# A change to a kernel

A Trainium2 kernel in Tile. Each change is traced through the code before it is run; then its result is given, and at the end why.

## The inputs

From the reference program:

~~~python
D_MODEL = 1024
BATCH = 1
SEQ = 512
DEPTH = 2
MIX_WIDTH = D_MODEL
ATTN_WIDTH = MIX_WIDTH // 2
POOL_WIDTH = MIX_WIDTH - ATTN_WIDTH
HEAD_DIM = 64
N_HEADS = ATTN_WIDTH // HEAD_DIM
N_KV_HEADS = 2
GROUP = N_HEADS // N_KV_HEADS
KV_WIDTH = N_KV_HEADS * HEAD_DIM
WINDOW = 128
BLOCK = 128
ROT_DIM = HEAD_DIM // 4
ROPE_THETA = 500000.0
POOL_WINDOWS = (2, 4, 8, 16)
N_POOL_GROUPS = len(POOL_WINDOWS)
POOL_GROUP_WIDTH = POOL_WIDTH // N_POOL_GROUPS
IN_WIDTH = ATTN_WIDTH + 2 * KV_WIDTH + POOL_WIDTH
D_FF = ((int(np.ceil(8 * D_MODEL / 3)) + 255) // 256) * 256
N_MOD = 6
EPS = 1e-6
NEG_INF = -1e30
DEPTH_2 = 1
HG_HEADS = 8
HG_DK = 128
HG_DV = D_MODEL // HG_HEADS
HG_DIM_K = HG_HEADS * HG_DK
HG_DIM_V = HG_HEADS * HG_DV
RET_HEADS = 4
RET_DK = 256
RET_DV = 256
RET_DIM_K = RET_HEADS * RET_DK
RET_DIM_V = RET_HEADS * RET_DV
ROPE_BASE = 10000.0
MAX_POS_OFFSET = 4096
CHUNK = 64
N_GROUPS = 4
EXPERTS_PER_GROUP = 8
N_EXPERTS = N_GROUPS * EXPERTS_PER_GROUP
def setup_inputs(seed=0):
    out = dict(first_inputs(seed))
    for name, value in second_inputs(seed + 1).items():
        if name != "x":
            out[name + "_2"] = value
    return out
def setup_inputs(seed=0):
    import zlib
    import numpy as np
    out = dict(_drawn_inputs(seed))
    spreads = {}
    factors = {'sinks': 2.987, 'b_group_2': 4.411, 'b_router_2': 2.768}
    for name, (base, spread) in spreads.items():
        noise = np.random.default_rng([zlib.crc32(name.encode()), seed]).standard_normal(out[name].shape)
        drawn = base * np.exp(spread * noise) if base else spread * noise
        out[name] = __import__('jax').numpy.asarray(drawn.astype(out[name].dtype))
    for name, factor in factors.items():
        out[name] = (out[name] * factor).astype(out[name].dtype)
    return out
~~~

## The kernel

This version passes the check below. Parts that the changes do not touch are left out, as marked.

~~~python
import math
from contextlib import ExitStack, contextmanager
import numpy as np
import concourse.bacc as bacc
import concourse.bass as bass
import concourse.tile as tile
from concourse import mybir
from concourse.bass_utils import run_bass_kernel_spmd
F32 = mybir.dt.float32
F32R = mybir.dt.float32r
BF16 = mybir.dt.bfloat16
I32 = mybir.dt.int32
U32 = mybir.dt.uint32
AF = mybir.ActivationFunctionType
OP = mybir.AluOpType
AX = mybir.AxisListType
PSUM = bass.MemoryType.PSUM
S = 512
D = 1024
KB = 8
# ... lines 21 to 25 left out
KE = 3
# ... lines 27 to 34 left out
def consts():
# ... lines 36 to 38 left out
    col = np.zeros((128, 1), np.float32)
# ... lines 40 to 58 left out
    return np.ascontiguousarray(np.concatenate([CONSTS[n] for n in CONST_COLS], axis=1))
class K:
# ... lines 61 to 63 left out
        self.sp = ctx.enter_context(tc.tile_pool(name="small", bufs=1))
# ... lines 65 to 70 left out
    def phase(self, name, side="left", **tags):
        with self.tc.tile_pool(name=name, bufs=1, side=side, reuse_waits="tile") as pool:
            for t, b in tags.items():
                self.tags[t] = (pool, b)
            old, self.ph = getattr(self, "ph", None), pool
            yield
            self.ph = old
            for t in tags:
                del self.tags[t]
    def blk(self, tag, dt=F32, name="b", shape=(128, 512)):
        self.n += 1
        pool, bufs = self.tags[tag]
        return pool.tile(list(shape), dt, tag=tag, bufs=bufs, name=f"{name}{self.n}")
# ... lines 84 to 86 left out
    def ps(self, name="ps", tag="acc"):
        self.n += 1
        return self.pp.tile([128, 512], F32, tag=tag, bufs=self.PS[tag], name=f"{name}{self.n}")
    def small(self, shape, tag, dt=F32, bufs=2):
        self.n += 1
        return self.sp.tile(shape, dt, tag=tag, bufs=bufs, name=f"{tag}{self.n}")
    def raw(self):
        return self.blk("raw", F32, "raw", (128, 2048))
    def split_into(self, hi, lo, src, parts=1, low=None):
        nc = self.nc
        low = low or nc.vector
        w = src.shape[-1] // parts
        for i in range(parts):
            s = slice(i * w, (i + 1) * w)
# ... lines 101 to 106 stand in the diff
        r = self.raw()
        for dst, src in aps(r):
# ... lines 109 to 116 stand in the diff
                lv = lo.rearrange("p (k h c) -> p k h c", k=nk, h=2)
            else:
                rv = r[:, :nk * 256].rearrange("p (k b c) -> p b k c", k=nk, b=2)[:, b]
                hv = hi.rearrange("p (k c) -> p k c", k=nk)
                lv = lo.rearrange("p (k c) -> p k c", k=nk)
            n = nk // self.parts
            for k in (slice(i, i + n) for i in range(0, nk, n)):
                nc.scalar.activation(hv[:, k], rv[:, k], AF.Copy)
# ... lines 125 to 146 left out
        self.ident = self.c["ident"]
# ... lines 148 to 150 left out
        nc.vector.tensor_scalar(self.rot, self.ident, 0.0, None, op0=OP.mult)
# ... lines 152 to 158 left out
    def vecs(self, name, rows, defer=False):
# ... lines 160 to 176 left out
    def sincos(self, pos, inv, nm, tag="U"):
# ... lines 178 to 183 left out
        nc.sync.dma_start(pi, bass.AP(tensor=pos.tensor, offset=pos.offset, ap=[[0, 128], [1, 512]]))
# ... lines 185 to 198 left out
    def load_x(self, gs=(0, 1), sq=None):
# ... lines 200 to 202 left out
        for g in gs:
# ... lines 204 to 206 left out
            for b in range(2 if sq is not None else 0):
                for i in range(2):
                    nc.scalar.activation(self.blk("U", F32, "sq"), r[:, b * 1024 + i * 512:b * 1024 + i * 512 + 512], AF.Square,
                                         accum_out=sq[:, 2 * g + b, i:i + 1])
# ... lines 211 to 222 left out
    def mod_steps(self, l, c0, n, bias, out, after, pe=True):
        nc, A = self.nc, self.A
        st = {}
# ... lines 226 to 261 left out
    def mod_groups(self, v, mod, gs):
        nc, A = self.nc, self.A
        def group(g):
            p = self.ps("mod", "mod")
            src = A["ada_w"][0].rearrange("(k p) (h n) -> p k h n", p=128, n=D)[:, :, 0:2, g * 256:g * 256 + 256]
# ... lines 267 to 298 left out
        p = self.ps("st", "t")
# ... lines 300 to 340 left out
        S, B, C = (a[:, hs] for a in self.acc)
        w = hs.stop - hs.start
        tmp = lambda n: self.blk("TL" if n == "xf" else "TH", F32, n)[:, :w]
# ... lines 344 to 354 left out
        nc.scalar.activation(d, F, AF.Square, scale=gg[:, m:m + 1])
# ... lines 356 to 359 left out
        hs = slice(h * 256, h * 256 + 256)
# ... lines 361 to 401 left out
    def gemm_cols(self, W, H, nk, mcols, out, half=None, ks=None):
        wh, wl = W[mcols]
        hs = slice(0, 512) if half is None else slice(half * 256, half * 256 + 256)
# ... lines 405 to 445 left out
    def std_slab(self, src, k0, nk, c0, ncol=256):
# ... lines 447 to 453 left out
        nc.scalar.activation(t, p, AF.Identity, bias=bias)
# ... lines 455 to 485 left out
        hi, lo = MX[4 + g] = self.pair("G")
        nc.scalar.activation(hi, p, AF.Copy, scale=sc)
        nc.vector.scalar_tensor_tensor(lo, p, sc, hi.bitcast(F32), op0=OP.mult, op1=OP.subtract)
        yield
    def attend(self, l, b0, q, kp, vp, MX, fill):
# ... lines 491 to 501 left out
        for i in range(N + 4):
# ... lines 503 to 546 left out
            if a:
# ... lines 548 to 551 left out
                nm = a["nm"] = self.small([128, 2], "nm", bufs=4)
# ... lines 553 to 566 left out
                        nc.gpsimd.tensor_tensor(v, v, sm[:, 1:2].to_broadcast([128, b["nk"]]), op=OP.mult)
# ... lines 568 to 581 left out
        W = self.std_slab(w_in, 0, 8, 512)
# ... lines 583 to 586 left out
    def layer(self, l, P, v, H, nxt, W=None):
# ... lines 588 to 603 left out
        def part(W, i, p, half=None, ks=None):
            self.gemm_cols(W, H, 8, i, p, half=half, ks=ks)
        W, W0 = W or self.in_slabs(l)
# ... lines 607 to 616 left out
        for nm, lst in (("k", kp), ("v", vp)):
# ... lines 618 to 625 left out
        part(W, 0, pst[0], half=1, ks=late)
# ... lines 627 to 629 left out
        W1 = self.q_slab(w_in, 1)
        self.low = ()
        part(W, 1, pst[1], half=1, ks=late)
        next(rk)
        tv = evac(pst[1], 53, "TA")
        part(W0, 0, pst[2], half=1, ks=late)
# ... lines 636 to 646 left out
        part(W0, 1, pst[3], half=1, ks=late)
# ... lines 648 to 667 left out
        part(Wu[0], 0, pu[0], ks=range(0, 4))
# ... lines 669 to 699 left out
        W = []
# ... lines 701 to 705 left out
        H = self.out_phase(W, MX, 8, None, True, P["gg_m"], P["gs_f"], P["sh_f"])
        F = None
        k0 = 0
        for nk in (6, 8, 8):
            G = []
            for j in range(k0 // 2, (k0 + nk) // 2):
# ... lines 712 to 719 left out
                pgu = [(self.ps("pg"), self.ps("pu")) for b in range(2)]
# ... lines 721 to 726 left out
                for b in range(2):
                    h, ks = (1, range(KE, 8)) if j == 0 else (None, range(8))
# ... lines 729 to 743 left out
    def out_phase(self, slabs, G, nk, F, final, gg, gs=None, sh=None):
# ... lines 745 to 750 left out
        H = None
        for m, h in order:
# ... lines 753 to 756 left out
            hs = slice(0, 512) if h is None else slice(h * 256, h * 256 + 256)
            if F is None:
                nc.scalar.activation(newF[m][:, hs], p[:, hs], AF.Copy)
            else:
                nc.vector.tensor_tensor(newF[m][:, hs], newF[m][:, hs], p[:, hs], op=OP.add)
            if final:
                self.stats(newF[m][:, hs], m, hs, gg, gs is not None)
                if m == 7:
                    H = H or self.newH()
# ... lines 766 to 772 stand in the diff
        self.nsink = []
        for l in range(2):
            t = self.ph.tile([128, 8], F32, name=f"sink{l}")
            s = A["sinks"][l]
            nc.sync.dma_start(t, bass.AP(tensor=s.tensor, offset=s.offset, ap=[[0, 128], [1, 8]]))
            nc.vector.tensor_scalar(t, t, -1.0, None, op0=OP.mult)
            self.nsink.append(t)
    def block1(self):
# ... lines 781 to 783 left out
        P0, st = self.mod_params(0, v0)
# ... lines 785 to 789 left out
        H = self.newH()
        for g, f in enumerate(st[0]):
            f()
            if g == WG:
                W = self.in_slabs(0)
# ... lines 795 to 799 left out
        H = self.layer(0, P0, v0, H, (P1["gs_m"], P1["sh_m"]), W)
# ... lines 801 to 804 left out
ALPHA = 2.0 ** 0.25
# ... lines 806 to 811 left out
    return np.ascontiguousarray(np.concatenate(m, axis=1).astype(np.float32))
# ... lines 813 to 824 left out
class K2(K):
    B2 = dict(O=16, M=8)
    HG = dict(KS=2, QP=2, X=2, Y=2, TA=1, TB=2, TH=2, TL=2, AD=1, q=2, T=2, sg=2)
    RT = dict(QK=8, V=4, A=8, sg=2, T=5, D=1)
    def half_slab(self, src, c0):
        nc = self.nc
        r = self.raw()
        nc.sync.dma_start(r[:, :1024].rearrange("p (k m) -> p k m", k=8),
                          src.rearrange("(k p) m -> p k m", p=128)[:, :, c0:c0 + 128])
# ... lines 834 to 841 stand in the diff
        nc.sync.dma_start(r.rearrange("p (k m) -> p k m", k=8),
                          src.rearrange("(k p) m -> p k m", p=128)[:, :, c0:c0 + 256])
        rv = r.rearrange("p (k m b) -> p b k m", k=8, b=2)
        out = []
        for b in range(2):
            hi, lo = self.pair_w(1024)
            hv, lv = (w.rearrange("p (k m) -> p k m", k=8) for w in (hi, lo))
            nc.scalar.activation(hv, rv[:, b], AF.Copy)
            nc.vector.tensor_tensor(lv, rv[:, b], hv.bitcast(F32), op=OP.subtract)
# ... lines 851 to 880 left out
    def head_norm(self, po, sg, g, n, O):
# ... lines 882 to 889 left out
        st, r = self.ps("st", tag="t"), sq[0]
        nc.tensor.matmul(st, lhsT=self.ones[:, 0:1].to_broadcast([128, 128]), rhs=r, start=True, stop=True)
        nc.scalar.activation(r, st, AF.Sqrt, bias=self.eps, scale=1.0 / n)
# ... lines 893 to 901 left out
        nc.scalar.activation(out, p, AF.Tanh, scale=0.5)
# ... lines 903 to 925 left out
        return bass.AP(tensor=t.tensor, offset=t.offset, ap=[list(t.ap[0]), [2 * h, n // (2 * h)], [n + h, 2], [1, h]])
# ... lines 927 to 929 left out
        return bass.AP(tensor=t.tensor, offset=t.offset + seg * m + 1,
                       ap=[list(t.ap[0]), [2, m // 2], [m - 1, 2], [0, h]])
    def hg_head(self, j, KS, QP, TOT, q, V, sg, gcol, O):
        nc = self.nc
        vc = slice((j % 2) * 128, (j % 2) * 128 + 128)
        def copies(h):
            X, Y = self.blk("X", F32, "X"), self.blk("Y", F32, "Y")
# ... lines 937 to 939 left out
        def update(h, TOT):
# ... lines 941 to 948 left out
            src = bass.AP(tensor=TOT.tensor, offset=TOT.offset, ap=[list(TOT.ap[0]), [2, 3 * m // 2], [1, 2]])
# ... lines 950 to 953 left out
        X, Y = copies(1)
# ... lines 955 to 964 left out
        for li, h in enumerate(LEVELS):
# ... lines 966 to 970 left out
            if h < 64:
                X, Y = copies(2 * h)
# ... lines 973 to 1008 left out
    def hgrn(self, H, O, v2):
# ... lines 1010 to 1012 left out
        V = None
        self.pace = 2.25
        for j in range(8):
# ... lines 1016 to 1037 left out
            if j % 2 == 0:
                W = self.full_slab(w, O_HI + c0)
                V = self.pair_v("M")
# ... lines 1041 to 1048 left out
    def branch(self, H, O, wb, og, M, first, MH=None):
        nc, A = self.nc, self.A
        G = {}
        def gates(j):
            W = self.std_slab(A["w_in_2"], 0, 8, og + 256 * j)
# ... lines 1054 to 1061 left out
        for j in range(4):
            if j + ahead < 4:
                gates(j + ahead)
            W = self.std_slab(wb, 0, 8, 256 * j)
# ... lines 1066 to 1110 left out
    def retention(self, H, O, v2):
        nc, A = self.nc, self.A
        w = A["w_in_2"]
        for j in range(4):
# ... lines 1115 to 1119 left out
            for off in (O_RQ, O_RK):
                W = self.eo_slab(w, off + c0)
# ... lines 1122 to 1126 left out
            AP = [self.pair("A") for _ in range(4)]
            self.side.append(self.ret_scores(pairs[0], pairs[1], Dt, AP))
            self.pace = 4
            W = self.full_slab(w, O_RV + c0)
            V = self.pair_v("V")
            self.gemm_tok(H, W, V)
            W = self.std_slab(w, 0, 8, O_RG + c0)
# ... lines 1134 to 1142 left out
    def mixer(self, H):
# ... lines 1144 to 1146 left out
        with self.phase("b2", side="right", **self.B2):
# ... lines 1148 to 1150 left out
            with self.phase("hg", side="right", **self.HG):
# ... lines 1152 to 1156 left out
                M = self.branch(H, O, A["w_branch_hg_2"], O_GA, None, True)
# ... lines 1158 to 1170 left out
DRAM = bass.MemoryType.DRAM
NE = 32
NX = 32
NL = 40
OOB = 8192.0
NS = 2
SOLO, HALF = 4, 20
UNITS = [(r, 1) for r in range(SOLO)] + [(r, 2) for r in range(SOLO, HALF, 2)] + [(r, 4) for r in range(HALF, NE, 4)]
# ... lines 1179 to 1193 stand in the diff
    return np.ascontiguousarray(np.concatenate([iota, tri, v, p, row, order[:, None]], axis=1).astype(np.float32))
class K3(K2):
    def router_setup(self):
        nc, A = self.nc, self.A
        T = lambda name, *s: self.mxp.tile([128, *s], F32, name=name)
        r = lambda n: A[n].rearrange("(m p) -> m p", p=128)
        self.ph = self.mxp
        gb = self.vecs("lnv", [(8, [(0, 128, r("ln1_g_2"))]), (8, [(0, 128, r("ln1_b_2"))])])
        wr, self.gw = T("wr", KB, NL), T("gw", KB, NL)
# ... lines 1203 to 1216 left out
        rows = self.small([1, 2 * NL], "srow", bufs=1)
# ... lines 1218 to 1237 left out
    def mix_out(self, H, MH):
        nc, A = self.nc, self.A
        W = [self.std_slab(A["w_out_2"], 0, 8, 256 * j) for j in range(4)]
        self.XU = self.keep.tile([128, 4, D], F32, name="xu")
        self.st = self.keep.tile([128, 4, 5, 6], F32, name="bn1")
# ... lines 1243 to 1255 left out
    def logits(self):
        nc, v = self.nc, self.nc.vector
        T = lambda name, *s: self.ph.tile([128, *s], F32, name=name)
# ... lines 1259 to 1269 left out
        L = T("L", 4, NL)
# ... lines 1271 to 1285 left out
    def route(self, L):
        nc, v = self.nc, self.nc.vector
        T = lambda name, *s, dt=F32: self.ph.tile([128, *s], dt, name=name)
        iota, val = self.cm[:, 0:128], self.cm[:, 256:264]
        gm, em = T("gm", 4, 8), T("em", 4, 8)
# ... lines 1291 to 1308 left out
        OH, M = self.keep.tile([128, 8, NE], F32, name="OH"), T("Mb", 4, NE, dt=BF16)
# ... lines 1310 to 1320 left out
                                 start=(c == cs[0]), stop=(c == cs[-1]))
        for c in range(4):
            m = nc.tensor.matmul(pk[0:NE, 0:1], lhsT=M[:, c, :], rhs=self.onesb[:, 0:1], start=(c == 0), stop=(c == 3))
        self.warm(m, 8)
# ... lines 1325 to 1331 stand in the diff
        xu = self.XU.rearrange("s b (p k) -> s b k p", k=8)
        def pick(t, g):
            for b in range(4):
                for i in range(4):
                    nc.tensor.matmul(t[:, i * 128:(i + 1) * 128], lhsT=xu[:, b, 4 * g + i, :], rhs=S[:, b, :],
                                         start=(b == 0 and i == 0), stop=(b == 3 and i == 3))
        X = self.x_parts(pick)
        C = self.keep.tile([128, 5, NE], F32, name="C")
        with self.tc.issue_after(last.ins):
# ... lines 1341 to 1364 left out
            Q, tmp, pos, pi, uf, lane = T("Q", 4, NE), T("tmp", 8, NE), T("pos", 8), T("pi", 8, dt=I32), T("uf", 8), T("lane", 8)
# ... lines 1366 to 1373 left out
            v.tensor_scalar(pi, pi, 7, None, op0=OP.arith_shift_right)
            v.tensor_copy(uf, pi)
            v.scalar_tensor_tensor(lane, uf, -128.0, pos, op0=OP.mult, op1=OP.add)
            R, V, V0 = T("R", 8, 128, dt=F32R), T("V", 8, NT, dt=F32R), T("V0", 8, NT)
            v.tensor_tensor(V0, iota[:, None, 0:NT].to_broadcast([128, 8, NT]), uf[:, :, None].to_broadcast([128, 8, NT]),
                            op=OP.is_equal)
            v.tensor_tensor(V, V0, val[:, :, None].to_broadcast([128, 8, NT]), op=OP.mult)
            v.tensor_tensor(R, iota[:, None, :].to_broadcast([128, 8, 128]), lane[:, :, None].to_broadcast([128, 8, 128]),
# ... lines 1382 to 1404 stand in the diff
        ex, z, d, r = T("ex", 4, 4), T("z", 4), T("dd", 4), T("rr", 4)
        v.tensor_tensor(ex, L[:, :, 0:4], gm[:, :, 0:1].to_broadcast([128, 4, 4]), op=OP.subtract)
        v.tensor_tensor(d, em[:, :, 1], em[:, :, 0], op=OP.subtract)
        nc.scalar.activation(ex, ex, AF.Exp)
        nc.scalar.activation(d, d, AF.Exp)
        nc.scalar.activation(self.small([128, 1], "sq"), d[:, 0:1], AF.Silu)
        v.reduce_sum(z, ex, axis=AX.X)
        v.reciprocal(z, z)
        W = self.wts = self.keep.tile([128, 4, 2], F32, name="wts")
        v.tensor_scalar(r, d, 1.0, None, op0=OP.add)
# ... lines 1415 to 1444 stand in the diff
        v.tensor_tensor(ov, cnt, cap, op=OP.subtract)
        yield
        v.tensor_scalar(nx, ov, 0.0, None, op0=OP.is_gt)
        for th in (128.0, 256.0, 384.0):
# ... lines 1449 to 1452 left out
        while s < NE:
# ... lines 1454 to 1459 left out
        Cx, tmp, rk, ob, bl, ge = T("Cx", 4, NE), T("tmx", 8, NE), T("rk", 8), T("ob", 8), T("bl", 8), T("ge", 8)
# ... lines 1461 to 1466 left out
        v.reduce_sum(rk, tmp, axis=AX.X)
        v.tensor_tensor(tmp, OH, ovb[:, None, :].to_broadcast([128, 8, NE]), op=OP.mult)
        v.reduce_sum(ob, tmp, axis=AX.X)
        yield
        v.tensor_scalar(ge, rk, 0.0, None, op0=OP.is_ge)
        v.tensor_scalar(bl, rk, 128.0, None, op0=OP.is_ge)
        for th in (256.0, 384.0):
            v.scalar_tensor_tensor(bl, rk, th, bl, op0=OP.is_ge, op1=OP.add)
        yield
# ... lines 1476 to 1489 stand in the diff
        v.tensor_tensor(xe, io, ovb[:, None, :].to_broadcast([128, NX, NE]), op=OP.is_ge)
        v.tensor_tensor(xb, io, inc[:, None, :].to_broadcast([128, NX, NE]), op=OP.is_lt)
        yield
        v.tensor_tensor(xe, xe, xb, op=OP.mult)
        v.tensor_tensor(xe, xe, iota[:, None, 0:NE].to_broadcast([128, NX, NE]), op=OP.mult)
        v.reduce_sum(xo, xe, axis=AX.X)
        self.xtab = self.keep.tile([128, NX + 1], I32, name="xtab")
        v.tensor_copy(self.xtab[:, 0:NX], xo)
        v.tensor_copy(self.xtab[:, NX:NX + 1], inc[:, NE - 1:NE])
    def row_load(self, ts, names):
        for t, n in zip(ts, names):
            src = self.A[n]
            self.nc.sync.dma_start(t, bass.AP(tensor=src.tensor, offset=src.offset, ap=[[0, 128], [1, D]]))
    def norm1(self):
        nc = self.nc
        for t in range(4):
            x = self.XU[:, t, :]
            nc.scalar.activation(x, x, AF.Identity, scale=self.lr[:, t:t + 1], bias=self.nmr[:, t:t + 1])
            nc.sync.dma_start(self.xs[t * 128:(t + 1) * 128, :], x)
    def moe_setup(self):
# ... lines 1510 to 1516 stand in the diff
        self.cm = k.tile([128, 298], F32, name="cm")
        nc.scalar.dma_start(self.cm, A["cmoe"])
        self.g8 = k.tile([128, 16], F32, name="g8")
        for i, n in enumerate(("ln1_g_2", "ln1_b_2")):
            nc.scalar.dma_start(self.g8[:, 8 * i:8 * i + 8], A[n].rearrange("(p k) -> p k", k=8))
        self.tri, self.onesb = (k.tile([128, 128], BF16, name=n) for n in ("tri", "onesb"))
        nc.vector.tensor_copy(self.tri, self.cm[:, 128:256])
# ... lines 1524 to 1557 stand in the diff
            return slice(r, r + 1)
        if r not in self.ev:
            self.ev[r] = self.nc.values_load(
                self.eid[0:1, r:r + 1], engines=(mybir.EngineType.SP,), min_val=0, max_val=NE - 1,
                skip_runtime_bounds_check_because="the table is a permutation of the experts")
        return bass.ds(self.ev[r], 1)
    def w_load(self, k, r):
        u, w, s, j = k
# ... lines 1566 to 1589 stand in the diff
    def weight(self, u, w):
        ks = [(u, w, s, j) for s in range(2) for j in range(UNITS[u][1])]
        self.prefetch(self.seq.index(ks[-1]) + 1)
        return lambda s, j: self.wp[u, w, s, j]
    def gather(self, xg, col):
        return self.nc.gpsimd.indirect_dma_start(out=xg, out_offset=None, in_=self.xs[:, :],
                                                 in_offset=bass.IndirectOffsetOnAxis(ap=col, axis=0),
# ... lines 1597 to 1609 stand in the diff
        v = xg.rearrange("s (p k) -> s k p", k=8)
        def fill(t, g):
            for i in range(4):
                self.nc.tensor.transpose(t[:, i * 128:(i + 1) * 128], v[:, 4 * g + i, :], self.ident)
        return self.x_parts(fill)
    def rowmm(self, out, X, k, W, first, last):
# ... lines 1616 to 1633 stand in the diff
    def h_transpose(self, h):
        nc = self.nc
        t = self.ps("ht", "t")
# ... lines 1637 to 1645 stand in the diff
        for k in range(4):
            for i in range(2):
# ... lines 1648 to 1664 stand in the diff
            n = ORDER[i + 1] if i + 1 < NU else None
            if i + 2 < NU:
                self.gather(XG[i % 2], col(self.tok, i + 2))
            if n is not None:
                X = self.x_transpose(XG[(i + 1) % 2])
                if i != 1:
                    g = self.product(X, n, 0)
            hT = self.h_transpose(h)
# ... lines 1673 to 1767 stand in the diff
            v.tensor_tensor(s[:, 2:3], s[:, 0:1], s[:, 1:2], op=OP.add)
            v.tensor_scalar(s[:, 2:3], s[:, 2:3], -1.0 / D, None, op0=OP.mult)
            nc.scalar.activation(y1, y0, AF.Square, bias=s[:, 2:3], accum_out=s[:, 3:4])
        def norm(t):
            y0, y1 = ys[t]
            s = st[t]
            nc.scalar.activation(s[:, 4:5], s[:, 3:4], AF.Sqrt, bias=self.lneps, scale=1.0 / D)
# ... lines 1775 to 1784 left out
            for i in range(2):
                c = slice(i * 512, (i + 1) * 512)
                v.scalar_tensor_tensor(y0[:, c], y0[:, c], s[:, 4:5], b[:, c], op0=OP.mult, op1=OP.add)
                nc.sync.dma_start(out[t * 128:(t + 1) * 128, c], y0[:, c])
        self.stages(4, total, spread, norm)
    def moe(self, H, MH, out):
        with self.phase("rb", side="right", rawb=6):
# ... lines 1792 to 1798 stand in the diff
                with self.phase("rt"):
# ... lines 1800 to 1807 stand in the diff
            with self.phase("b1", side="right", **self.B1):
                H = self.block1()
            MH = self.mixer(H)
            self.moe(H, MH, out)
INPUTS = ["x", "c", "positions", "ada_w", "ada_b", "w_in", "b_in", "sinks", "pool_w", "pool_scale", "w_out", "w_gate",
          "w_up", "w_down", "g_pre_mix", "g_post_mix", "g_pre_ffn", "g_post_ffn", "positions_2", "w_in_2",
          "hg_lb_logits_2", "hg_norm_g_2", "ret_norm_g_2", "w_branch_hg_2", "w_branch_ret_2", "w_out_2", "ln1_g_2",
          "ln1_b_2", "w_group_2", "b_group_2", "w_router_2", "b_router_2", "w1_2", "w3_2", "w2_2", "ln2_g_2",
# ... lines 1816 to 1831 left out
~~~

## The check

Each version is built for the chip and then run in the instruction-level simulator with its race detector on. The run must end, and the outputs must be finite and agree with the reference within bounds. A version can fail by a data race, a semaphore race, a deadlock, NaN or inf, wrong values, a read of memory that it has not written, or a refusal by the build. The simulator fills memory that was never written with NaN and refuses most reads of bytes that still belong to an earlier tile. Tile gives a tile its slot at its first write; tiles of one tag take their slots in the order in which the code first writes them, while other ready work may be reordered; a deadlock over slots is found when the kernel is built.

## Change 1, to the kernel above

~~~diff
--- before.py
+++ after.py
@@ -101,6 +101,9 @@
             nc.scalar.activation(hi[:, s], src[:, s], AF.Copy)
             last = low.tensor_tensor(lo[:, s], src[:, s], hi[:, s].bitcast(F32), op=OP.subtract)
         return last
+    def pair_w(self, n):
+        w = self.blk("w", F32R, "w", (128, 2048))
+        return w[:, 0:n], w[:, 1024:1024 + n]
     def slab(self, aps, nk=8, swap=False):
         nc = self.nc
         self.tick(self.rate)
@@ -109,8 +112,7 @@
             nc.sync.dma_start(dst, src)
         out = []
         for b in range(2):
-            hi = self.blk("whi", F32R, "whi", (128, nk * 128))
-            lo = self.blk("wlo", F32R, "wlo", (128, nk * 128))
+            hi, lo = self.pair_w(nk * 128)
             if swap:
                 rv = r[:, :nk * 256].rearrange("p (k h b c) -> p b k h c", k=nk, h=2, b=2)[:, b]
                 hv = hi.rearrange("p (k h c) -> p k h c", k=nk, h=2)
@@ -766,7 +768,7 @@
                     self.norms(h, newF, gg, gs, sh, H)
         return H or newF
     B1 = dict(G=16, Q=12, U=4, TH=4, TL=4, TA=2, TB=1)
-    W1 = dict(raw=3, whi=4, wlo=4)
+    W1 = dict(raw=3, w=4)
     def tables(self):
         nc, A = self.nc, self.A
         self.sn1, self.cs1 = self.sincos(A["positions"], self.c["inv1"], "r1")
@@ -834,8 +836,6 @@
         w = self.pair_w(1024)
         self.split_into(w[0], w[1], r[:, :1024])
         return [w]
-    def pair_w(self, n):
-        return self.blk("whi", F32R, "whi", (128, n)), self.blk("wlo", F32R, "wlo", (128, n))
     def eo_slab(self, src, c0):
         nc = self.nc
         r = self.raw()
@@ -1179,15 +1179,15 @@
 NU, NT = len(UNITS), 16
 ORDER = (0, 1, 12, 2, 13, 3, 4, 5, 6, 7, 8, 9, 10, 11, 14)
 ULAST = ORDER[-1]
-QOV, QGB = 5, 7
-SLOTS = dict(b=6, r=3, w=4, h=4)
+QOV = 5
+SLOTS = dict(b=6, r=3, w=4, m=2)
 def const_moe():
     p = np.arange(128)[:, None]
     j = np.arange(128)[None, :]
     iota = np.broadcast_to(j, (128, 128))
     tri = (p < j)
     t = np.arange(4)[None, :, None] * 128 + p[:, :, None]
-    v = (2 * t + np.arange(2)[None, None, :] + 1).reshape(128, 8)
+    v = np.broadcast_to(t + 1, (128, 4, 2)).reshape(128, 8)
     e = np.arange(128)
     order = np.where(e < NE, NE - 1 - e, 0) + 65536 * np.maximum(NS - e, 0)
     row = np.broadcast_to(order[None, :NE], (128, NE))
@@ -1325,7 +1325,7 @@
         pc = p[:, :5 * NE].rearrange("p (b e) -> p b e", b=5)
         v.tensor_tensor(nv.rearrange("p (b k) -> p b k", k=2), nv.rearrange("p (b k) -> p b k", k=2),
                         pc[:, 0:4, 0:1].to_broadcast([128, 4, 2]), op=OP.add)
-        S = self.blk("y", F32, "pick", (128, 4, 128))
+        S = self.blk("H", F32, "pick", (128, 4, 128))
         for b in range(4):
             v.tensor_scalar(S[:, b], iota, nv[:, 2 * b:2 * b + 1], None, op0=OP.is_equal)
             last = v.scalar_tensor_tensor(S[:, b], iota, nv[:, 2 * b + 1:2 * b + 2], S[:, b], op0=OP.is_equal, op1=OP.add)
@@ -1382,23 +1382,41 @@
                             op=OP.is_equal)
         ga = self.product(X, 0, 0, self.ps("ga", "mod"))
         with self.tc.issue_after(self.xlast.ins), self.tc.issue_after(self.plast.ins):
-            self.tab, self.tok = self.table(R, V, NT, "m")
-            self.weights(L, gm, em, V0, R)
-        tk, self.tk4 = T("tk", 1), self.keep.tile([128, 4], F32, name="tk4")
-        v.tensor_copy(tk, self.tok[:, ULAST:ULAST + 1])
-        v.tensor_scalar(self.tk4, self.cm[:, 0:4], -128.0, tk, op0=OP.mult, op1=OP.add)
+            self.tok, self.tokf = self.table(R, V, NT, "m")
+            self.ws = self.weights(L, gm, em, V0, R)
+            self.scale_x()
         return X, ga, OH, C
     def table(self, R, V, n, nm):
         nc, v = self.nc, self.nc.vector
         p = self.ps("tb", "t")
         for i in range(8):
             nc.tensor.matmul(p[:, :n], lhsT=R[:, i, :], rhs=V[:, i, :], start=(i == 0), stop=(i == 7))
-        tz = self.small([128, n], "tz")
-        tab, tok = (self.keep.tile([128, n], I32, name=x + nm) for x in ("tab", "tok"))
+        tz, tok, tokf = self.small([128, n], "tz"), self.keep.tile([128, n], I32, name="tok" + nm), self.keep.tile([128, n], F32, name="tf" + nm)
         v.tensor_scalar(tz, p[:, :n], 0.0, OOB, op0=OP.is_equal, op1=OP.mult)
-        v.scalar_tensor_tensor(tab, p[:, :n], -1.0, tz, op0=OP.add, op1=OP.add)
-        v.tensor_scalar(tok, tab, 1, None, op0=OP.arith_shift_right)
-        return tab, tok
+        v.scalar_tensor_tensor(tok, p[:, :n], -1.0, tz, op0=OP.add, op1=OP.add)
+        v.tensor_copy(tokf, tok)
+        return tok, tokf
+    def slot_weights(self, V0, R, n, nm):
+        nc, v = self.nc, self.nc.vector
+        w = self.ph.tile([128, 8, n], F32, name="wv" + nm)
+        V = self.ph.tile([128, 8, 2, n], F32R, name="wV" + nm)
+        h, l = V[:, :, 0, :], V[:, :, 1, :]
+        v.tensor_tensor(w, V0, self.wts.rearrange("p b k -> p (b k)")[:, :, None].to_broadcast([128, 8, n]), op=OP.mult)
+        v.tensor_copy(h, w)
+        v.tensor_tensor(l, w, h.bitcast(F32), op=OP.subtract)
+        p = self.ps("sw", "t")
+        for i in range(8):
+            nc.tensor.matmul(p[:, 0:2 * n], lhsT=R[:, i, :], rhs=V[:, i].rearrange("p a b -> p (a b)"), start=(i == 0), stop=(i == 7))
+        ws = self.keep.tile([128, n], F32, name="ws" + nm)
+        v.tensor_copy(ws, p[:, 0:n])
+        v.tensor_tensor(ws, ws, p[:, n:2 * n], op=OP.add)
+        return ws
+    def scale_x(self):
+        gb = [self.part(self.wp["r", "ln1_g_2", "ln1_b_2"], c, D) for c in (0, D)]
+        for t in range(4):
+            x = self.XU[:, t, :]
+            self.nc.vector.scalar_tensor_tensor(x, x, ALPHA, gb[0], op0=OP.mult, op1=OP.mult)
+            self.nc.vector.scalar_tensor_tensor(x, gb[1], ALPHA, x, op0=OP.mult, op1=OP.add)
     def weights(self, L, gm, em, V0, R):
         nc, v = self.nc, self.nc.vector
         T = lambda name, *s: self.ph.tile([128, *s], F32, name=name)
@@ -1415,30 +1433,10 @@
         v.reciprocal(r, r)
         v.tensor_tensor(W[:, :, 0], z, r, op=OP.mult)
         v.tensor_tensor(W[:, :, 1], W[:, :, 0], d, op=OP.mult)
-        w = T("wv", 8)
-        V = self.ph.tile([128, 8, 2], F32R, name="wV")
-        h, l = V[:, :, 0], V[:, :, 1]
-        v.tensor_tensor(w, V0[:, :, ULAST], W.rearrange("p b k -> p (b k)"), op=OP.mult)
-        v.tensor_copy(h, w)
-        v.tensor_tensor(l, w, h.bitcast(F32), op=OP.subtract)
-        p = self.ps("sw", "t")
-        for i in range(8):
-            nc.tensor.matmul(p[:, 0:2], lhsT=R[:, i, :], rhs=V[:, i, :], start=(i == 0), stop=(i == 7))
-        self.ws = self.keep.tile([128, 1], F32, name="ws")
-        v.tensor_copy(self.ws, p[:, 0:1])
-        v.tensor_tensor(self.ws, self.ws, p[:, 1:2], op=OP.add)
+        return self.slot_weights(V0, R, NT, "m")
     def extra(self, OH, C):
         v = self.nc.vector
-        st = [None, 512]
-        def T(name, *s, dt=F32):
-            n = math.prod(s)
-            if n > 512:
-                return self.blk("y", dt, name, (128, *s))
-            if st[1] + n > 512:
-                st[:] = [self.blk("Y", F32, "ex"), 0]
-            t = st[0][:, st[1]:st[1] + n]
-            st[1] += n
-            return t.rearrange("p (a b) -> p a b", b=s[-1]) if len(s) == 2 else t
+        T = lambda name, *s, dt=F32: self.ph.tile([128, *s], dt, name=name)
         iota, val, cnt = self.cm[:, 0:128], self.cm[:, 256:264], C[:, 4, :]
         OHb = OH.rearrange("p (b k) e -> p b k e", k=2)
         cap, (ov, nx, t0, inc, ovb) = self.cap, (T(n, NE) for n in ("ov", "nx", "t0", "inc", "ovb"))
@@ -1476,14 +1474,15 @@
         v.scalar_tensor_tensor(rk, bl, -128.0, rk, op0=OP.mult, op1=OP.add)
         v.tensor_tensor(ob, ob, bl, op=OP.add)
         yield
-        ob1, V, R = T("Vx", 8, NX), self.blk("Y", F32R, "Vx")[:, :8 * NX].rearrange("p (a b) -> p a b", b=NX), T("Rx", 8, 128, dt=F32R)
+        ob1, V, R = T("obx", 8, NX), T("Vx", 8, NX, dt=F32R), T("Rx", 8, 128, dt=F32R)
         v.tensor_tensor(ob1, iota[:, None, 0:NX].to_broadcast([128, 8, NX]), ob[:, :, None].to_broadcast([128, 8, NX]),
                         op=OP.is_equal)
-        v.tensor_tensor(ge, ge, val, op=OP.mult)
-        v.tensor_tensor(V, ob1, ge[:, :, None].to_broadcast([128, 8, NX]), op=OP.mult)
+        v.tensor_tensor(ob1, ob1, ge[:, :, None].to_broadcast([128, 8, NX]), op=OP.mult)
+        v.tensor_tensor(V, ob1, val[:, :, None].to_broadcast([128, 8, NX]), op=OP.mult)
         v.tensor_tensor(R, iota[:, None, :].to_broadcast([128, 8, 128]), rk[:, :, None].to_broadcast([128, 8, 128]),
                         op=OP.is_equal)
-        self.xtab2, self.xtok = self.table(R, V, NX, "x")
+        self.xtok, self.xtokf = self.table(R, V, NX, "x")
+        self.xws = self.slot_weights(ob1, R, NX, "x")
         yield
         xe, xb, xo = T("xe", NX, NE), T("xb", NX, NE), T("xo", NX)
         io = iota[:, 0:NX, None].to_broadcast([128, NX, NE])
@@ -1510,7 +1509,6 @@
         nc, A = self.nc, self.A
         dram = self.ctx.enter_context(self.tc.tile_pool(name="dram", bufs=1, space=DRAM))
         self.xs = dram.tile([512, D], F32, name="xs")
-        self.yb = dram.tile([1024, D], F32, name="yb")
         k = self.keep
         self.lneps = k.tile([128, 1], F32, name="lneps")
         nc.vector.memset(self.lneps, LN_EPS)
@@ -1524,34 +1522,24 @@
         nc.vector.memset(self.onesb, 1.0)
         seq = lambda u, w: [(u, w, s, j) for s in range(2) for j in range(UNITS[u][1])]
         self.seq = sum((seq(u, w) for u, w in ((0, 0), (0, 1), (1, 0), (0, 2), (1, 1), (1, 2))), [])
+        self.seq.append(("r", "ln1_g_2", "ln1_b_2"))
+        self.static = len(self.seq)
         for i, u in enumerate(ORDER):
             n = ORDER[i + 1] if i + 1 < NU else None
             if n is None:
-                self.seq += [("y", t) for t in range(4)] + [("r", "ln2_g_2", "ln2_b_2")]
+                self.seq.append(("r", "ln2_g_2", "ln2_b_2"))
             for k, w in ((n, 0), (u, 2), (n, 1)):
                 if k is not None and k >= NS:
                     self.seq += seq(k, w)
-            if i == QGB:
-                self.seq.append(("r", "ln1_g_2", "ln1_b_2"))
         self.slots = sum(([k] * n for k, n in SLOTS.items()), [])
-        self.wp, self.nld, self.nslot, self.ev = {}, 0, 0, {}
-    def slot(self, whole=False):
-        n = len(self.slots)
-        while whole and self.slots[self.nslot % n] == "h":
-            self.nslot += 1
-        k = self.slots[self.nslot % n]
-        self.nslot += 1
-        if k == "b":
-            return [self.blk("rawb", F32, "rawb", (128, 2048))]
-        if k == "r":
-            return [self.raw()]
-        if k == "w":
-            return [self.blk("whi", F32, "rw", (128, 1024)), self.blk("wlo", F32, "rw", (128, 1024))]
-        return [self.blk("H", F32, "rw") for _ in range(4)]
+        self.wp, self.nld, self.ev = {}, 0, {}
+    TAGS = dict(b="rawb", r="raw", w="w", m="m", n="n")
+    def slot(self):
+        self.slots.append(self.slots.pop(0))
+        return self.blk(self.TAGS[self.slots[-1]], F32, "ew", (128, 2048))
     @staticmethod
     def part(r, o, n=512):
-        w = 2048 // len(r)
-        return r[o // w][:, o % w:o % w + n]
+        return r[:, o:o + n]
     def expert(self, u, j):
         r = UNITS[u][0] + j
         if r < NS:
@@ -1566,24 +1554,14 @@
         rows = 2 if w == 2 else 4
         src = self.A[("w1_2", "w3_2", "w2_2")[w]][self.expert(u, j)].rearrange("o a b -> (o a) b")
         v = src.rearrange("(p k) f -> p k f", k=2 * rows)[:, s * rows:(s + 1) * rows, :]
-        n = rows // len(r)
-        for i, t in enumerate(r):
-            if n:
-                self.nc.sync.dma_start(t.rearrange("p (k f) -> p k f", k=n), v[:, i * n:(i + 1) * n, :])
-            else:
-                c = i % 2 * 512
-                self.nc.sync.dma_start(t, v[:, i // 2, c:c + 512])
+        self.nc.sync.dma_start(r.rearrange("p (k f) -> p k f", k=rows), v)
     def prefetch(self, n=None):
-        n = 12 if n is None else min(n, len(self.seq))
-        yv = self.yb.rearrange("(t k) d -> t k d", k=2)
+        n = self.static if n is None else min(n, len(self.seq))
         while self.nld < n:
             k = self.seq[self.nld]
-            r = self.wp[k] = self.slot(isinstance(k[0], str))
+            r = self.wp[k] = self.slot()
             if k[0] == "r":
                 self.row_load((self.part(r, 0, D), self.part(r, D, D)), k[1:])
-            elif k[0] == "y":
-                for i in range(2):
-                    self.nc.sync.dma_start(self.part(r, i * D, D), yv[k[1] * 128:(k[1] + 1) * 128, i, :])
             else:
                 self.w_load(k, r)
             self.nld += 1
@@ -1597,13 +1575,14 @@
                                                  bounds_check=511, oob_is_err=False)
     def x_parts(self, fill):
         nc = self.nc
-        X = self.blk("XT", F32, "x", (128, 1024))
+        X = []
         for g in range(2):
             t = self.ps("xt", "t")
+            X.append(self.blk("H", F32, "x"))
             fill(t, g)
             for i in range(4):
                 k = 4 * g + i
-                self.xlast = nc.scalar.activation(X[:, k * 128:(k + 1) * 128], t[:, i * 128:(i + 1) * 128], AF.Identity,
+                self.xlast = nc.scalar.activation(X[g][:, i * 128:(i + 1) * 128], t[:, i * 128:(i + 1) * 128], AF.Identity,
                                                   scale=self.g8[:, k:k + 1], bias=self.g8[:, 8 + k:9 + k])
         return X
     def x_transpose(self, xg):
@@ -1616,18 +1595,18 @@
         n = 128 // len(W)
         for j, w in enumerate(W):
             kw = {} if n == 128 else dict(tile_position=(0, n * j))
-            self.plast = self.nc.tensor.matmul(out[n * j:n * j + n, :], lhsT=X[:, k * 128 + n * j:k * 128 + n * j + n], rhs=w,
+            self.plast = self.nc.tensor.matmul(out[n * j:n * j + n, :], lhsT=X[k // 4][:, k % 4 * 128 + n * j:k % 4 * 128 + n * j + n], rhs=w,
                                                start=first, stop=last, **kw)
-    def product(self, X, u, m, p=None):
+    def product(self, X, u, m, p=None, ks=range(KB)):
         p = p or self.ps("gu")
         w = self.weight(u, m)
-        for k in range(KB):
+        for k in ks:
             W = [self.part(w(k // 4, j), k % 4 * 512) for j in range(UNITS[u][1])]
             self.rowmm(p, X, k, W, k == 0, k == KB - 1)
         return p
     def hidden(self, g, u):
         nc = self.nc
-        h = self.blk("hs", F32, "hs")
+        h = self.blk("H", F32, "hs")
         nc.scalar.activation(h, g, AF.Silu)
         nc.vector.tensor_tensor(h, h, u, op=OP.mult)
         return h
@@ -1637,9 +1616,9 @@
         v = h.rearrange("s (p k) -> s k p", k=4)
         for k in range(4):
             self.hlast = nc.tensor.transpose(t[:, k * 128:(k + 1) * 128], v[:, k, :], self.ident)
-        HT = self.blk("HT", F32, "hT")
+        HT = self.blk("H", F32, "hT")
         nc.scalar.activation(HT, t, AF.Copy)
-        return HT
+        return [HT]
     def down(self, h, u):
         ps = [self.ps("yp"), self.ps("yp")]
         w = self.weight(u, 2)
@@ -1648,17 +1627,34 @@
                 W = [self.part(w(k // 2, j), k % 2 * D + i * 512) for j in range(UNITS[u][1])]
                 self.rowmm(ps[i], h, k, W, k == 0, k == 3)
         return ps
-    def evict(self, ps):
-        y = self.blk("y", F32, "y", (128, D))
-        self.nc.scalar.activation(y[:, 0:512], ps[0], AF.Copy)
-        self.nc.vector.tensor_copy(y[:, 512:], ps[1])
-        return y
-    def scatter(self, y, col):
-        self.nc.gpsimd.indirect_dma_start(out=self.yb[:, :], out_offset=bass.IndirectOffsetOnAxis(ap=col, axis=0),
-                                          in_=y, in_offset=None, bounds_check=1023, oob_is_err=False)
+    def weighted(self, ps, ws, tf):
+        nc, v = self.nc, self.nc.vector
+        Y = []
+        for p in ps:
+            hi, lo = self.blk("H", F32R, "yh"), self.blk("H", F32R, "yl")
+            nc.scalar.activation(hi, p, AF.Copy, scale=ws)
+            v.scalar_tensor_tensor(lo, p, ws, hi.bitcast(F32), op0=OP.mult, op1=OP.subtract)
+            Y.append((hi, lo))
+        tk = self.small([128, 4], "tk4")
+        v.tensor_scalar(tk, self.cm[:, 0:4], -128.0, tf, op0=OP.mult, op1=OP.add)
+        sel = self.blk("H", F32R, "sel", (128, 4, 128))
+        v.tensor_tensor(sel, self.cm[:, None, 0:128].to_broadcast([128, 4, 128]), tk[:, :, None].to_broadcast([128, 4, 128]),
+                        op=OP.is_equal)
+        return Y, sel
+    def combine(self, Y, sel, t, i, accum=None):
+        p = self.ps("yc", "t")
+        for j in range(2):
+            self.nc.tensor.matmul(p, lhsT=sel[:, t, :], rhs=Y[i][j], start=(j == 0), stop=(j == 1))
+        x = self.XU[:, t, i * 512:(i + 1) * 512]
+        if accum is None:
+            self.nc.vector.tensor_tensor(x, p, x, op=OP.add)
+        else:
+            self.nc.vector.scalar_tensor_tensor(x, p, 1.0, x, op0=OP.mult, op1=OP.add, accum_out=accum)
     def experts(self, X, ga, later, out):
         nc, XG = self.nc, self.XG
         col = lambda t, i: t[:, ORDER[i]:ORDER[i] + 1]
+        sub = ExitStack()
+        sub.enter_context(self.phase("rx"))
         self.gather(XG[1], col(self.tok, 1))
         h = self.hidden(ga, self.product(X, 0, 1))
         for i, u in enumerate(ORDER):
@@ -1673,95 +1669,70 @@
             ps = self.down(hT, u)
             if i == 1:
                 g = self.product(X, n, 0)
-            if i == QGB:
-                k = "r", "ln1_g_2", "ln1_b_2"
-                self.prefetch(self.seq.index(k) + 1)
-                gb = [self.part(self.wp[k], c, D) for c in (0, D)]
-                for t in range(4):
-                    x = self.XU[:, t, :]
-                    nc.vector.scalar_tensor_tensor(x, x, ALPHA, gb[0], op0=OP.mult, op1=OP.mult)
-                    nc.vector.scalar_tensor_tensor(x, gb[1], ALPHA, x, op0=OP.mult, op1=OP.add)
+            y = self.weighted(ps, col(self.ws, i), col(self.tokf, i))
             if n is None:
-                self.finish(self.evict(ps), out)
+                self.finish(y, out)
                 break
-            self.scatter(self.evict(ps), col(self.tab, i))
-            if i == 0:
-                z = self.blk("y", F32, "z", (128, D))
-                nc.gpsimd.memset(z, 0.0)
-                self.scatter(z, col(self.tab, NU - 1))
-            h = self.hidden(g, self.product(X, n, 1))
-            for _ in range(4):
-                next(later, None)
+            p = self.product(X, n, 1, None, range(0, 4))
+            for t in range(4):
+                for j in range(2):
+                    self.combine(*y, t, j)
+            h = self.hidden(g, self.product(X, n, 1, p, range(4, KB)))
+            if i < 2:
+                for _ in range(8 if i == 0 else 99):
+                    next(later, None)
+            if i == 1:
+                sub.close()
+                sub.enter_context(self.phase("m2", n=2))
+                self.slots[:0] = ["n", "n"]
             if i == QOV:
                 self.prefetch(self.nld + len(self.slots) - 1)
-                for _ in later:
-                    pass
-                self.overflow()
-    def overflow(self):
+                self.overflow(XG[(i + 1) % 2])
+        sub.close()
+    def overflow(self, xg):
         nc = self.nc
         nv = nc.values_load(self.xtab[0:1, NX:NX + 1], min_val=0, max_val=NX)
         with self.tc.For_i(0, nv, 1) as i:
             ev = nc.values_load(self.xtab[0:1, bass.ds(i, 1)], min_val=0, max_val=NE - 1)
             cols = []
-            for t in (self.xtok, self.xtab2):
-                c = self.small([128, 1], "xc", I32)
+            for t, dt in ((self.xtok, I32), (self.xtokf, F32), (self.xws, F32)):
+                c = self.small([128, 1], "xc" + str(len(cols)), dt, 1)
                 nc.vector.tensor_copy(c, t[:, bass.ds(i, 1)])
                 cols.append(c)
-            xg = self.blk("y", F32, "xg", (128, D))
             nc.gpsimd.memset(xg, 0.0)
             self.gather(xg, cols[0])
             X = self.x_transpose(xg)
             def wx(j):
                 src = self.A[("w1_2", "w3_2", "w2_2")[j]][bass.ds(ev, 1)].rearrange("o a b -> (o a) b")
-                rows = 1 if j == 2 else 2
-                v = src.rearrange("(p k) f -> p k f", k=4 * rows)
-                for s in range(4):
-                    r = self.blk("y", F32, "xw", (128, D))
-                    nc.sync.dma_start(r.rearrange("p (k f) -> p k f", k=rows), v[:, s * rows:(s + 1) * rows, :])
+                v = src.rearrange("(p k) f -> p k f", k=4 if j == 2 else KB)
+                for k in range(KB):
+                    r = self.blk("H", F32, "xw")
+                    nc.sync.dma_start(r, v[:, k // 2, k % 2 * 512:k % 2 * 512 + 512] if j == 2 else v[:, k, :])
                     yield r
             pg = []
             for j in range(2):
                 p = self.ps("gu")
-                for s, r in enumerate(wx(j)):
-                    for a in range(2):
-                        self.rowmm(p, X, 2 * s + a, [r[:, a * 512:a * 512 + 512]], s + a == 0, s + a == 4)
+                for k, r in enumerate(wx(j)):
+                    self.rowmm(p, X, k, [r], k == 0, k == KB - 1)
                 pg.append(p)
             h = self.h_transpose(self.hidden(*pg))
             ps = [self.ps("yp"), self.ps("yp")]
-            for s, r in enumerate(wx(2)):
-                for a in range(2):
-                    self.rowmm(ps[a], h, s, [r[:, a * 512:a * 512 + 512]], s == 0, s == 3)
-            self.scatter(self.evict(ps), cols[1])
+            for k, r in enumerate(wx(2)):
+                self.rowmm(ps[k % 2], h, k // 2, [r], k < 2, k > 5)
+            y = self.weighted(ps, cols[2], cols[1])
+            for t in range(4):
+                for j in range(2):
+                    self.combine(*y, t, j)
     def finish(self, y, out):
         nc, v = self.nc, self.nc.vector
         g, b = (self.part(self.wp["r", "ln2_g_2", "ln2_b_2"], c, D) for c in (0, D))
-        ys = [[self.part(self.wp["y", t], c, D) for c in (0, D)] for t in range(4)]
-        dw = self.blk("hs", F32, "dw", (128, 4, 128))
-        nc.gpsimd.tensor_tensor(dw, self.ident[:, None, :].to_broadcast([128, 4, 128]),
-                                self.wts[:, :, 1:2].to_broadcast([128, 4, 128]), op=OP.mult)
-        sel = self.blk("hs", F32R, "sel", (128, 4, 128))
-        v.tensor_tensor(sel, self.cm[:, None, 0:128].to_broadcast([128, 4, 128]),
-                        self.tk4[:, :, None].to_broadcast([128, 4, 128]), op=OP.is_equal)
-        Y, st = [], {}
-        for i in range(2):
-            c = slice(i * 512, (i + 1) * 512)
-            hi, lo = self.blk("Y", F32R, "yh"), self.blk("Y", F32R, "yl")
-            nc.scalar.activation(hi, y[:, c], AF.Copy, scale=self.ws)
-            v.scalar_tensor_tensor(lo, y[:, c], self.ws, hi.bitcast(F32), op0=OP.mult, op1=OP.subtract)
-            Y.append((hi, lo))
-        for t, (r, _) in enumerate(ys):
-            nc.vector.scalar_tensor_tensor(r, r, self.wts[:, t, 0:1], self.XU[:, t, :], op0=OP.mult, op1=OP.add)
+        tmp = [self.slot() for _ in range(2)]
+        ys = [(self.XU[:, t, :], self.part(tmp[t // 2], t % 2 * D, D)) for t in range(4)]
+        st = {}
         def total(t):
-            y0, y1 = ys[t]
             st[t] = self.small([128, 6], "lst", bufs=4)
             for i in range(2):
-                c = slice(i * 512, (i + 1) * 512)
-                p = self.ps("yc")
-                nc.tensor.matmul(p, lhsT=dw[:, t, :], rhs=y1[:, c], start=True, stop=False)
-                for j in range(2):
-                    nc.tensor.matmul(p, lhsT=sel[:, t, :], rhs=Y[i][j], start=False, stop=(j == 1))
-                v.scalar_tensor_tensor(y0[:, c], p, 1.0, y0[:, c], op0=OP.mult, op1=OP.add,
-                                       accum_out=st[t][:, i:i + 1])
+                self.combine(*y, t, i, st[t][:, i:i + 1])
         def spread(t):
             y0, y1 = ys[t]
             s = st[t]
@@ -1792,7 +1763,7 @@
             self.moe_setup()
             self.mix_out(H, MH)
             self.mx.close()
-            with self.phase("mo", XT=2, y=3):
+            with self.phase("mo", m=2):
                 self.XG = [self.ph.tile([128, D], F32, name=f"xg{i}") for i in range(2)]
                 for x in self.XG:
                     self.nc.gpsimd.memset(x, 0.0)
@@ -1800,8 +1771,7 @@
                     L = self.logits()
                     self.norm1()
                     X, ga, *x = self.route(L)
-                with self.phase("mp", HT=2, hs=2, Y=4):
-                    self.experts(X, ga, self.extra(*x), out)
+                self.experts(X, ga, self.extra(*x), out)
     def run(self, out, ctx):
         self.load_consts()
         with self.phase("w1", **self.W1), ExitStack() as self.ctx, self.phase("hh", side="right", H=16):
~~~

### Trace

1. The diff, in order.
- `pair_w` moves to `K`: one tag `w`, shape (128, 2048), hi at columns 0:n, lo at 1024:1024+n. `W1` becomes `raw=3, w=4`.
- `SLOTS` becomes b=6, r=3, w=4, m=2; `QGB` goes; `const_moe` makes `val` equal token + 1.
- `pick` moves from tag `y` to `H`.
- `table` returns `tok` (I32) and `tokf` (F32); new `slot_weights` and `scale_x`; `weights` returns all 16 columns.
- `extra` takes tiles from `self.ph`.
- `yb` and scatter go; `slot`, `part`, `w_load` and `prefetch` use whole (128, 2048) tiles.
- `x_parts` returns two `H` tiles; `rowmm`, `product`, `hidden` and `h_transpose` follow.
- New `weighted` and `combine` accumulate into `XU`.
- `experts` opens `rx`, later `m2`; `overflow` borrows an `XG`; `finish` shrinks; `mo` holds `m=2`.

2. `pair_w`. The largest nk printed is 8, so n = 1024 and lo ends at 2048. Old bytes: 4 × 4096 + 4 × 4096 = 32768. New: 4 × 8192 = 32768. Pairs in flight stay four. Callers using `blk("whi", ...)` in left-out lines cannot be seen; every printed one is converted.

3. Slot ring. `UNITS` has 4 single, 8 double and 3 quadruple units, NU = 15. The six static groups give 12 entries, plus the `r` row: `self.static` = 13. The first 13 slots are b×6, r×3, w×4, so no `m` tile is asked for before phase `mo`. Does taking all four `w` block a later slab? The old prefetch already took all three `raw`, which every printed slab needs first; the call itself is in left-out lines. In `mix_out` the slabs are the function's first statements.

4. First refills. The sequence after entry 12 is (12,0) at 13..20 and (12,1) at 21..28. At i=1, `down(hT, u)` reads entries 10, 11; then `product(X, n, 0)` takes m, m, b0..b5. The b tiles held entries 0..5, read by products emitted earlier. (12,1) takes r×3 (old 6, 7, 8), w×4 (old 9..12) and m again for 28, which replaces 13, read by (12,0). Entry 12 was read in `scale_x`. No wait needs a later reader.

5. `self.slots[:0] = ["n", "n"]` comes after both. The next pops are `n`, `n`, and the period is 17, matching buffer counts 6+3+4+2+2. At QOV=5, `prefetch(self.nld + 16)` is emitted with every loaded entry already consumed, so 16 of 17 slots are obtainable before the loop.

6. End of the ring. For i=14 the sequence is the `ln2` row, then 8 entries of (14,2). `tmp` takes two more: ten slots past the row, fewer than 17. Entry N−17 was consumed. `y1` is written by the Square activation before use, and `finish` runs before `sub.close()`, so tag `n` still exists.

7. Is the `scale_x` row written in time? `row_load` fills 0:1024 and 1024:2048 in the static prefetch, under key `("r", "ln1_g_2", "ln1_b_2")`, the tuple `scale_x` indexes. `XU` must be read unscaled by `pick` and by the DMA into `xs`; `norm1` and `pick` both precede it in the code, so Tile's write-after-read waits cover it. The gathered path applies `g8` itself.

8. `table` and `val`. Slot value: sum of R·V = token + 1, minus 1 gives the token; empty gives 8191, above `bounds_check=511`, so no row is fetched. V0 separates the 16 columns. `tk = tokf - 128·{0..3}`, with `cm[:, 0:4]` = 0..3; `sel` is 1 only for the right block and token. For 8191 the values are 7807 and more, matching nothing in 0..127.

9. Empty slots: is the row NaN? XG is memset to zero and afterwards holds earlier finite rows. Its weight is 0 and its `sel` row zero.

10. `slot_weights`. w is [128,8,n], V is [128,8,2,n]; `V[:, i]` flattens to 2n columns, 32 or 64, inside one bank. `start` at i=0, `stop` at 7. The last add reads one PSUM input; the Trainium skill's PSUM page allows at most one for VectorE. For overflow, `ob1` already carries `ge`, so non-overflow picks contribute nothing. `self.wts` is filled before the call.

11. PSUM interleaving. `product(X, n, 1, None, range(0, 4))` leaves a group open while `combine` runs `start=True` matmuls. `p` has tag `acc` and `yc` has tag `t`, separate PSUM tiles. The PSUM page's rule concerns groups sharing a bank and quadrant; two live Tile PSUM tiles do not share a bank. The second half starts at k=4 with first false and stops at 7. Closed.

12. `H` ring, 16 × 2 KiB. One trip writes X two, hT one, yh/yl four, sel one, h one: nine. Every tile is read within that trip or the next, and X(n) is finished after product(n,1). Sixteen suffice. In `overflow` 24 `xw` tiles pass through, each read by the matmul straight after it; the tile held across is `h`.

13. XG in `overflow(XG[(i + 1) % 2])` with i=5: XG[0]. It received column i=6 at i=4 and was transposed at i=5. XG[1] holds column 7, gathered at i=5, and is read at i=6. XG[0] is next written at i=6 with column 8. No live data is destroyed.

14. Overflow indices. For w2, v is [128,4,1024]; k=0..7 gives row k//2, half k%2, psum k%2, `start` for k<2 and `stop` for k>5. w1 and w3 give [128,8,512]. `rowmm(ps, h, k // 2, ...)` reads `h[0]`, since `h_transpose` returns a list. Correct.

15. `extra` lifetimes. `T` reads `self.ph` at call time; `rx` is open for i=0 (8 steps) and i=1 (99 steps). The printed yields are far fewer than 107, so it is exhausted before `sub.close()`; lasting results are in `keep`.

16. Space. Old: XG 8192 + XT 8192 + y 12288 + mp 16384 = 45056. New at `rx`: XG 8192 + m 16384 + printed tiles: 640 (five NE) + 512 Cx + 1024 tmx + 128 + 1024 obx + 1024 Vx + 4096 Rx + 1024 wvx + 2048 wVx + 4096 xe + 4096 xb + 128 xo = 19840, total 44416. That is 640 lower, with a few hundred bytes of growth in `keep` and `small`. During `rt` the base falls from 28672 to 24576 against about 1.4 KiB of growth. `m2`: 40960. Left-out tiles in `extra` might consume the remaining margin, but the total against the limit cannot be formed.

17. `finish`. `combine(*y, t, i, accum)` adds the last unit and gives row sums in columns 0 and 1, which `spread` adds. Each token's two contributions plus ALPHA·(gamma·x + beta) are in `XU`: earlier units and overflow through `combine`, unit 14 here. `XU` updates all go through tracked tiles, loop included.

18. Weighing: no fault appeared. The riskiest new access is the overflow's reuse of XG[0], closed by `X = self.x_transpose(XG[(i + 1) % 2])` earlier in the same trip. What remains open is space and unseen callers of the old tags. The forecast is a pass.

Verdict before the run: it passes the check (chance of passing: 82 in 100).

### Result

The version deadlocked.

~~~text
DeadlockException: Deadlock detected!
Tile x2832_17146 (needed by I-17109, BassTileLoopBlock from kernel.py::1695) is waiting for a slot of tag 'H' of pool 'hh' (bufs=16); only 1 of that tag's slots is held (by hs2811_17048), but this control-flow block can't start until as many are free as its body uses.
If the tiles on a line above must be live at the same time, raise bufs= for their tag or give some of them another tag.
  line 1798, in kernel: with tile.TileContext(nc) as tc:
~~~

## Trying a fix

The message says that x2832, an `H` tile of pool `hh`, cannot get its slot because the `For_i` block starts only when all the slots its body uses are free. One is held, by hs2811. In the body, tag `H` serves two `x`, 24 `xw`, one `hs`, one `hT`, two `yh`, two `yl` and one `sel`: 33 tiles, so all 16 slots. At i=QOV, `h = self.hidden(...)` is written before `overflow` and read by `h_transpose` in the next trip, so its slot is never free before the loop. The change set this off by moving `hidden` from `hs` to `H` and the loop's `xw` from `y` to `H`. A repair has to leave no `H` tile live across the loop. Only the QOV trip crosses it, so that one `h` gets a tag in `m2`; the ring and the loop stay.

~~~diff
--- before.py
+++ after.py
@@ -1605,7 +1605,7 @@
             self.rowmm(p, X, k, W, k == 0, k == KB - 1)
         return p
-    def hidden(self, g, u):
-        nc = self.nc
-        h = self.blk("H", F32, "hs")
+    def hidden(self, g, u, tag="H"):
+        nc = self.nc
+        h = self.blk(tag, F32, "hs")
         nc.scalar.activation(h, g, AF.Silu)
         nc.vector.tensor_tensor(h, h, u, op=OP.mult)
@@ -1678,5 +1678,5 @@
                 for j in range(2):
                     self.combine(*y, t, j)
-            h = self.hidden(g, self.product(X, n, 1, p, range(4, KB)))
+            h = self.hidden(g, self.product(X, n, 1, p, range(4, KB)), "hs" if i == QOV else "H")
             if i < 2:
                 for _ in range(8 if i == 0 else 99):
@@ -1684,5 +1684,5 @@
             if i == 1:
                 sub.close()
-                sub.enter_context(self.phase("m2", n=2))
+                sub.enter_context(self.phase("m2", n=2, hs=1))
                 self.slots[:0] = ["n", "n"]
             if i == QOV:
~~~

The only tile named as a holder leaves `H`; the `x`, `hT`, `yh`, `yl` and `sel` tiles of the trip have their last readers before the loop, so 16 slots come free. Tag `hs` has one slot and one tile, open from i=1 to the end. It adds 2048 bytes to the 40960 of `m2`: 43008, below the 44416 counted at `rx`. What could remain is a second fault in or after the loop that the deadlock hid, such as a race or another tag's count. Chance of passing: 82 in 100.

The patched version passed the check.

The run confirms that keeping the QOV trip's `h` out of `H` ends the deadlock and that no second fault follows; the patched version was not run on a chip. The patch cures the fault for the check and adds no order. It gives up 2048 bytes in `m2` and no part of the change. The sentence before the run that a repair has to leave no `H` tile live across the loop is too strict. By the message's rule the body's use could be lowered instead: with the 24 `xw` tiles in another tag the body would write nine `H` tiles, and the held `h` would fit beside them in 16 slots. That variant was not run.

## Why change 1 failed

The rule that decides the case comes from the message: a control-flow block starts only when as many slots are free as its body uses. Slots that turn over inside the body do not help a tile that is held when the block begins, if that tile's last reader stands behind the block.

In the kernel before change 1 `h` crossed the loop too, but in tag `hs` with two buffers, of which the body's `hidden` took one.

On a chip. The build stops while the instructions are being ordered, so no program exists and nothing reaches a chip.

The trace in hindsight. Step 12 went wrong. It saw both halves, "24 `xw` tiles pass through" and "the tile held across is `h`", yet had closed with "Sixteen suffice". It assumed that a ring covering one ordinary trip also covers the loop. It never asked how many `H` slots must be free when `For_i` begins.

Comparing with the removed lines would have shown that `hs=2` and the separate `y` and `XT` tags kept the held tile away from the loop's `xw` and `x` tiles.

Step 18 then ranked the `XG[0]` reuse as riskiest and repeated the miss. Other recounted numbers hold: nine `H` tiles a trip, the slot order in steps 4 to 6, and the 44416-byte total. The patched version leaves that ring as it is.

To carry over. When a change moves tiles into a tag that a dynamic Tile loop or another control-flow block uses, list every tile of that tag that is written before the block and read after it, and check that the buffers left free when the block starts cover what its body uses.
